# A change to a kernel

A Trainium2 kernel in Tile. Each change is traced through the code before it is run; then its result is given, and at the end why.

## The inputs

From the reference program:

~~~python
D_MODEL = 1024
BATCH = 1
SEQ = 512
DEPTH = 2
HEAD_DIM = 64
N_TOK_HEADS = 12
N_KV_HEADS = 3
GQA_GROUP = N_TOK_HEADS // N_KV_HEADS
N_MEM_HEADS = 4
N_MEM = 256
Q_W = N_TOK_HEADS * HEAD_DIM
KV_W = N_KV_HEADS * HEAD_DIM
QM_W = N_MEM_HEADS * HEAD_DIM
IN_W = Q_W + 2 * KV_W + QM_W
MIX_WIDTH = Q_W + QM_W
D_FF = -(-8 * D_MODEL // (3 * 256)) * 256
N_MIXERS = 3
BLOCK = 128
A_RADIUS = 128
C_GROUPS = ((128, 1), (512, 4), (2048, 16))
ROPE_THETA = 500000.0
ROPE_DIMS = HEAD_DIM // 4
AXIAL_THETA = 10000.0
GRID_W = 64
EPS = 1e-6
N_A = (DEPTH + 2) // N_MIXERS
N_B = (DEPTH + 1) // N_MIXERS
ATTN_SCALE = HEAD_DIM ** -0.5
kernel_name = 'hybrid_interleaved_window_axial_dilated_encoder'
_drawn_inputs = setup_inputs
def setup_inputs(seed: int = 0) -> dict:
    key = jax.random.key(seed)
    ks = jax.random.split(key, 14)
    nrm = jax.random.normal
    f32 = jnp.float32
    return {
        'x': nrm(ks[0], (BATCH, SEQ, D_MODEL), f32),
        'mem': nrm(ks[1], (BATCH, N_MEM, D_MODEL), f32),
        'mem_norm_g': 1.0 + 0.02 * nrm(ks[2], (D_MODEL,), f32),
        'w_in': nrm(ks[3], (DEPTH, D_MODEL, IN_W), f32) * D_MODEL ** -0.5,
        'w_mem_kv': nrm(ks[4], (DEPTH, D_MODEL, 2 * QM_W), f32) * D_MODEL ** -0.5,
        'w_o': nrm(ks[5], (DEPTH, MIX_WIDTH, D_MODEL), f32) * MIX_WIDTH ** -0.5,
        'g_mix_pre': 1.0 + 0.02 * nrm(ks[6], (DEPTH, D_MODEL), f32),
        'g_mix_post': 1.0 + 0.02 * nrm(ks[7], (DEPTH, D_MODEL), f32),
        'attn_sink': 0.5 * nrm(ks[8], (N_A, N_TOK_HEADS), f32),
        'qk_norm_g': 1.0 + 0.02 * nrm(ks[9], (N_B, 2, HEAD_DIM), f32),
        'w_gate_up': nrm(ks[10], (DEPTH, D_MODEL, 2 * D_FF), f32) * D_MODEL ** -0.5,
        'w_down': nrm(ks[11], (DEPTH, D_FF, D_MODEL), f32) * D_FF ** -0.5,
        'g_ffn_pre': 1.0 + 0.02 * nrm(ks[12], (DEPTH, D_MODEL), f32),
        'g_ffn_post': 1.0 + 0.02 * nrm(ks[13], (DEPTH, D_MODEL), f32),
    }
def setup_inputs(seed=0):
    import zlib
    import numpy as np
    out = dict(_drawn_inputs(seed))
    spreads = {}
    factors = {'mem_norm_g': 4.064,
     'attn_sink': 64.0,
     'qk_norm_g': 8.0,
     'g_ffn_pre': 2.764,
     'g_ffn_post': 3.769}
    for name, (base, spread) in spreads.items():
        noise = np.random.default_rng([zlib.crc32(name.encode()), seed]).standard_normal(out[name].shape)
        drawn = base * np.exp(spread * noise) if base else spread * noise
        out[name] = __import__('jax').numpy.asarray(drawn.astype(out[name].dtype))
    for name, factor in factors.items():
        out[name] = (out[name] * factor).astype(out[name].dtype)
    return out
~~~

## The kernel

This version passes the check below.

~~~python
from contextlib import ExitStack
import numpy as np
import concourse.bass as bass
from concourse import mybir
F32 = mybir.dt.float32
F32R = mybir.dt.float32r
AF = mybir.ActivationFunctionType
OP = mybir.AluOpType
AX = mybir.AxisListType
P = 128
S = 512
NT = S // P
D = 1024
KD = D // P
DEPTH = 2
NH = 12
NG = 3
NMH = 4
HD = 64
NMEM = 256
DFF = 2816
NF = DFF // P
EPS = 1e-6
LAG = 1.5
VLAG = 0.4
F0 = 0.3
F1 = 0.8
BIG = 1e37
def _unit_layout(w, k0, nk, c0, nc_):
    v = w[k0 * P:(k0 + nk) * P, c0:c0 + nc_].reshape(nk, P, nc_)
    return v.transpose(1, 0, 2).reshape(P, nk * nc_)
def _pack(w_in, w_mem_kv, w_o, w_gate_up, w_down):
    wkv = np.empty((DEPTH, 4, P, 768), np.float32)
    wq = np.empty((DEPTH, 4, 2, P, 1024), np.float32)
    wm = np.empty((DEPTH, 4, P, 1024), np.float32)
    wo = np.empty((DEPTH, 2, KD // 2, P, 1024), np.float32)
    wgu = np.empty((DEPTH, NF, 2, P, 1024), np.float32)
    wd = np.empty((DEPTH, 2, NF // 2, P, 1024), np.float32)
    for l in range(DEPTH):
        for u in range(4):
            wkv[l, u] = _unit_layout(w_in[l], 2 * u, 2, 768, 384)
            wm[l, u] = _unit_layout(w_mem_kv[l], 2 * u, 2, 0, 512)
        for c in range(4):
            c0 = 256 * c if c < 3 else 1152
            for u in range(2):
                wq[l, c, u] = _unit_layout(w_in[l], 4 * u, 4, c0, 256)
        for h in range(2):
            for u in range(KD // 2):
                wo[l, h, u] = _unit_layout(w_o[l], 2 * u, 2, 512 * h, 512)
            for u in range(NF // 2):
                wd[l, h, u] = _unit_layout(w_down[l], 2 * u, 2, 512 * h, 512)
        for f in range(NF):
            for b in range(2):
                wgu[l, f, b] = _unit_layout(w_gate_up[l], 0, KD, b * DFF + f * P, P)
    return dict(wkv=wkv, wq=wq, wm=wm, wo=wo, wgu=wgu, wd=wd)
def _tables():
    ident = np.eye(P, dtype=np.float32)
    r = np.arange(P)[:, None]
    c = np.arange(P)[None, :]
    mask = np.zeros((P, 3 * P), np.float32)
    mask[:, :P] = np.where(c >= r, 0.0, BIG)
    mask[:, 2 * P:] = np.where(c <= r, 0.0, BIG)
    def tab(pos, n, theta):
        e = (np.arange(0, n, 2, dtype=np.float32) / np.float32(n)).astype(np.float64)
        inv = (np.float64(theta) ** -e).astype(np.float32)
        ang = (pos.astype(np.float32)[:, None] * inv[None, :]).astype(np.float64)
        return np.cos(ang).astype(np.float32), np.sin(ang).astype(np.float32)
    pos = np.arange(S)
    ca, sa = tab(pos, 16, 500000.0)
    cr, sr = tab(pos // 64, 32, 10000.0)
    cc, sc = tab(pos % 64, 32, 10000.0)
    ta = np.stack([np.concatenate([ca, ca], 1), np.concatenate([-sa, sa], 1)])
    tb = np.stack([np.concatenate([cr, cr, cc, cc], 1), np.concatenate([-sr, sr, -sc, sc], 1)])
    ta = ta.reshape(2, NT, P, 16).transpose(2, 0, 1, 3).reshape(P, -1)
    tb = tb.reshape(2, NT, P, 64).transpose(2, 0, 1, 3).reshape(P, -1)
    return dict(ident=ident, mask=mask, ropea=np.ascontiguousarray(ta), ropeb=np.ascontiguousarray(tb))
def _rows(ap, n):
    return bass.AP(tensor=ap.tensor, offset=ap.offset, ap=[[0, P], [1, n]])
class Trunk:
    def __init__(self, tc, a):
        self.tc, self.nc, self.a = tc, tc.nc, a
    def pool(self, stack, name, side="left", **kw):
        return stack.enter_context(self.tc.tile_pool(name=name, bufs=1, side=side, reuse_waits="tile", **kw))
    def psum(self, stack, name):
        return stack.enter_context(self.tc.tile_pool(name=name, bufs=1, space=bass.MemoryType.PSUM,
                                                      reuse_waits="tile"))
    def unit(self, src):
        nc, n = self.nc, src.shape[-1]
        raw = self.wraw.tile([P, 1024], F32, tag="raw", name="raw", bufs=3)
        hi = self.whl.tile([P, 1024], F32R, tag="hi", name="whi", bufs=4)
        lo = self.whl.tile([P, 1024], F32R, tag="lo", name="wlo", bufs=4)
        nc.sync.dma_start(raw[:, :n], src)
        nc.scalar.activation(hi[:, :n], raw[:, :n], AF.Copy)
        nc.vector.tensor_sub(lo[:, :n], raw[:, :n], hi[:, :n].bitcast(F32))
        return hi, lo
    def mm3(self, out, lh, ll, rh, rl, first, last):
        mm = self.nc.tensor.matmul
        mm(out, lh, rh, start=first, stop=False)
        mm(out, lh, rl, start=False, stop=False)
        mm(out, ll, rh, start=False, stop=last)
    def split(self, hi, lo, src):
        self.nc.scalar.activation(hi, src, AF.Copy)
        self.nc.vector.tensor_sub(lo, src, hi.bitcast(F32))
    def rstd(self, r, ss, n):
        g = self.nc.gpsimd
        g.tensor_scalar(r, ss, 1.0 / n, EPS, op0=OP.mult, op1=OP.add)
        g.tensor_tensor(r, r, self.mhalf[:, :r.shape[1]], op=OP.pow)
    def norm_pool(self, stack):
        self.npool = self.pool(stack, "norm", side="right")
    def gain(self, src, tag):
        g = self.npool.tile([P, D], F32, tag=tag, name="gain", bufs=1)
        self.nc.scalar.dma_start(g, _rows(src, D))
        return g
    def pre_norm(self, xt, g, his, los, t, nq=4):
        nc = self.nc
        h = self.npool.tile([P, D], F32, tag="h", name="h", bufs=1)
        ss = self.small.tile([P, 1], F32, tag="ss", name="ss", bufs=4)
        r = self.small.tile([P, 1], F32, tag="r", name="r", bufs=4)
        nc.scalar.activation(h, xt, AF.Square, accum_out=ss)
        self.rstd(r, ss, D)
        nc.vector.scalar_tensor_tensor(h, xt, r, g, op0=OP.mult, op1=OP.mult)
        for b in range(2):
            tp = self.tps.tile([P, 4, P], F32, tag="t", name="tp", bufs=2)
            for k in range(4):
                nc.tensor.transpose(tp[:, k], h[:, (4 * b + k) * P:(4 * b + k + 1) * P], self.ident)
            k0 = 4 * b
            sl = (slice(None), slice(k0 % nq, k0 % nq + 4), slice(t * P, (t + 1) * P))
            self.split(his[k0 // nq][sl], los[k0 // nq][sl], tp)
    def new_hT(self):
        self.hT = [[self.hp.tile([P, 4, S], F32R, tag=f"h{q}{z}", name="hT", bufs=1) for q in range(2)]
                   for z in range(2)]
        return self.hT
    def hslice(self, z, k, c0, c1):
        return self.hT[z][k // 4][:, k % 4, c0:c1]
    def mk_tiles(self, pool):
        return dict(a=pool.tile([P, NMH, NMEM], F32R, name="kma", tag="kma"),
                    b=pool.tile([P, NMH, NMEM], F32R, name="kmb", tag="kmb"),
                    v=pool.tile([P, 2, NMH, P], F32R, name="vm", tag="vm"))
    def mem_kv(self, l, mk, mT, stage):
        nc = self.nc
        w = [self.unit(self.a["wm"][l, u]) for u in range(4)]
        for m in range(2):
            ps = self.aps.tile([P, 512], F32, tag="acc", name="ps", bufs=2)
            for k in range(KD):
                ms = (slice(None), k, slice(m * P, (m + 1) * P))
                c = slice((k % 2) * 512, (k % 2) * 512 + 512)
                self.mm3(ps, mT[0][ms], mT[1][ms], w[k // 2][0][:, c], w[k // 2][1][:, c], k == 0, k == KD - 1)
            kv = ps.rearrange("p (z h d) -> p z h d", z=2, d=HD)
            k2 = stage.tile([P, 4, P], F32R, tag="q2", name="k2", bufs=2)
            self.split(k2[:, :, :HD], k2[:, :, HD:], kv[:, 0])
            self.split(mk["v"][:, m, :, :HD], mk["v"][:, m, :, HD:], kv[:, 1])
            self.keys(k2, mk["a"], mk["b"], m, 4)
    def keys(self, k2, ka, kb, t, n):
        nc = self.nc
        tp = self.tps.tile([P, 4, P], F32, tag="t", name="tp", bufs=2)
        for h in range(n):
            nc.tensor.transpose(tp[:, h], k2[:, h].bitcast(F32), self.ident)
        c = slice(t * P, (t + 1) * P)
        nc.scalar.activation(ka[:, :, c], tp[:, :n], AF.Copy)
        nc.vector.tensor_copy(kb[:HD, :, c], tp[HD:, :n])
        nc.vector.tensor_copy(kb[HD:, :, c], tp[:HD, :n])
    def rope_a(self, x, t, n):
        v = self.nc.vector
        tmp = self.core.tile([P, 4, 16], F32, tag="rt", name="rt", bufs=2)
        cs, sn = self.ropet[:, 0, t], self.ropet[:, 1, t]
        v.tensor_mul(tmp[:, :n, 0:8], x[:, :n, 8:16], sn[:, None, 0:8].to_broadcast([P, n, 8]))
        v.tensor_mul(tmp[:, :n, 8:16], x[:, :n, 0:8], sn[:, None, 8:16].to_broadcast([P, n, 8]))
        v.tensor_mul(x[:, :n, 0:16], x[:, :n, 0:16], cs[:, None, :].to_broadcast([P, n, 16]))
        v.tensor_add(x[:, :n, 0:16], x[:, :n, 0:16], tmp[:, :n])
    def rope_b(self, x, t, n, z):
        nc = self.nc
        v = nc.vector
        tmp = self.core.tile([P, 4, HD], F32, tag="rt", name="rt", bufs=2)
        ss = self.small.tile([P, 4], F32, tag="ss4", name="ss4", bufs=2)
        nc.scalar.activation(tmp[:, :n], x[:, :n], AF.Square)
        v.tensor_reduce(ss[:, :n], tmp[:, :n], axis=AX.X, op=OP.add)
        r = self.small.tile([P, 4], F32, tag="r4", name="r4", bufs=2)
        self.rstd(r[:, :n], ss[:, :n], HD)
        v.tensor_mul(x[:, :n], x[:, :n], r[:, :n, None].to_broadcast([P, n, HD]))
        gc, gs = self.gt[:, z, 0, t], self.gt[:, z, 1, t]
        for b in range(2):
            for h in range(2):
                o = slice(32 * b + 16 * h, 32 * b + 16 * h + 16)
                i = slice(32 * b + 16 * (1 - h), 32 * b + 16 * (1 - h) + 16)
                v.tensor_mul(tmp[:, :n, o], x[:, :n, i], gs[:, None, o].to_broadcast([P, n, 16]))
        v.tensor_mul(x[:, :n], x[:, :n], gc[:, None, :].to_broadcast([P, n, HD]))
        v.tensor_add(x[:, :n], x[:, :n], tmp[:, :n])
    def rope(self, l, x, t, n, z):
        if l == 0:
            self.rope_a(x, t, n)
        else:
            self.rope_b(x, t, n, z)
    def kv_pieces(self, l):
        nc = self.nc
        self.ka = self.core.tile([P, NG, S], F32R, name="ka", tag="ka")
        self.kb = self.core.tile([P, NG, S], F32R, name="kb", tag="kb")
        self.vs = self.core.tile([P, NT, NG, P], F32R, name="vs", tag="vs")
        w = [self.unit(self.a["wkv"][l, u]) for u in range(4)]
        def prod(t, st, u):
            if u == 0:
                st["ps"] = self.aps.tile([P, 512], F32, tag="acc", name="ps", bufs=2)
            ps = st["ps"]
            for k in (2 * u, 2 * u + 1):
                c = slice((k % 2) * 384, (k % 2) * 384 + 384)
                self.mm3(ps[:, :384], self.hslice(0, k, t * P, t * P + P), self.hslice(1, k, t * P, t * P + P),
                         w[u][0][:, c], w[u][1][:, c], k == 0, k == KD - 1)
            if u == 3:
                kv = ps[:, :384].rearrange("p (z h d) -> p z h d", z=2, d=HD)
                self.split(self.vs[:, t, :, :HD], self.vs[:, t, :, HD:], kv[:, 1])
                kx = self.core.tile([P, 4, HD], F32, tag="qx", name="kx", bufs=3)
                nc.scalar.activation(kx[:, :NG], kv[:, 0], AF.Copy)
                self.rope(l, kx, t, NG, 1)
                st["k2"] = self.core.tile([P, 4, P], F32R, tag="q2", name="k2", bufs=3)
                self.split(st["k2"][:, :NG, :HD], st["k2"][:, :NG, HD:], kx[:, :NG])
        out = []
        for t in range(NT):
            st = {}
            out += [lambda t=t, st=st, u=u: prod(t, st, u) for u in range(4)]
            out.append((6, lambda t=t, st=st: self.keys(st["k2"], self.ka, self.kb, t, NG)))
        return out
    def q_pieces(self, l, c, qTs, lag):
        nc = self.nc
        w = []
        def prod(t, st, u):
            if not w:
                w.extend(self.unit(self.a["wq"][l, c, z]) for z in range(2))
                qTs[c] = self.core.tile([P, 4, S], F32R, tag="qT", name="qT", bufs=2)
            if u == 0:
                st["ps"] = self.aps.tile([P, 512], F32, tag="acc", name="ps", bufs=2)
            ps = st["ps"]
            for k in (2 * u, 2 * u + 1):
                cs = slice((k % 4) * 256, (k % 4) * 256 + 256)
                self.mm3(ps[:, :256], self.hslice(0, k, t * P, t * P + P), self.hslice(1, k, t * P, t * P + P),
                         w[k // 4][0][:, cs], w[k // 4][1][:, cs], k == 0, k == KD - 1)
            if u == 3:
                qx = self.core.tile([P, 4, HD], F32, tag="qx", name="qx", bufs=3)
                q = ps[:, :256].rearrange("p (h d) -> p h d", d=HD)
                if l == 1 and c < 3:
                    nc.scalar.activation(qx, q, AF.Copy)
                else:
                    nc.scalar.activation(qx, q, AF.Copy, scale=-(HD ** -0.5))
                if c < 3:
                    self.rope(l, qx, t, 4, 0)
                st["q2"] = self.core.tile([P, 4, P], F32R, tag="q2", name="q2", bufs=3)
                self.split(st["q2"][:, :, :HD], st["q2"][:, :, HD:], qx)
        def stage(t, st):
            tp = self.tps.tile([P, 4, P], F32, tag="t", name="tp", bufs=2)
            for h in range(4):
                nc.tensor.transpose(tp[:, h], st["q2"][:, h].bitcast(F32), self.ident)
            nc.scalar.activation(qTs[c][:, :, t * P:(t + 1) * P], tp, AF.Copy)
        out = []
        for t in range(NT):
            st = {}
            out += [lambda t=t, st=st, u=u: prod(t, st, u) for u in range(4)]
            out.append((lag, lambda t=t, st=st: stage(t, st)))
        return out
    def score(self, hd, i):
        nc = self.nc
        nk, sink = hd["nk"], hd["sink"]
        if i == 0:
            hd["rng"] = [(max(0, z - 1), min(NT, z + 2)) if sink is not None else (0, nk) for z in range(NT)]
            hd["nm"] = self.small.tile([P, 4], F32, tag="nm", name="nm", bufs=4)
            hd["den"] = self.small.tile([P, 4], F32, tag="den", name="den", bufs=4)
            hd["p"] = []
        nm, den = hd["nm"], hd["den"]
        k0, k1 = hd["rng"][i]
        n = (k1 - k0) * P
        s = self.aps.tile([P, 512], F32, tag="s", name="s", bufs=3)
        qi = hd["q"]()[:, i * P:(i + 1) * P]
        nc.tensor.matmul(s[:, :n], qi, hd["ka"][:, k0 * P:k1 * P], start=True, stop=False)
        nc.tensor.matmul(s[:, :n], qi, hd["kb"][:, k0 * P:k1 * P], start=False, stop=True)
        w = 3 * P if sink is not None else nk * P
        p = self.core.tile([P, w], F32, tag=f"p{nk}", name="p", bufs=self.pbufs[nk])
        src = s
        if sink is not None:
            off = (k0 - i + 1) * P
            nc.vector.tensor_tensor_reduce(p[:, :n], s[:, :n], self.mask[:, off:off + n], scale=1.0,
                                           scalar=self.nsink[:, sink:sink + 1], op0=OP.add, op1=OP.min,
                                           accum_out=nm[:, i:i + 1])
            src = p
        else:
            nc.vector.tensor_reduce(nm[:, i:i + 1], s[:, :n], axis=AX.X, op=OP.min)
        nc.scalar.activation(p[:, :n], src[:, :n], AF.Exp, bias=nm[:, i:i + 1], scale=-1.0,
                             accum_out=den[:, i:i + 1])
        hd["p"].append(p)
        if i < NT - 1:
            return
        rd = self.small.tile([P, 4], F32, tag="rd", name="rd", bufs=4)
        if sink is not None:
            es = self.small.tile([P, 4], F32, tag="es", name="es", bufs=3)
            nc.scalar.activation(es, nm, AF.Exp, bias=self.sink[:, sink:sink + 1], scale=1.0)
            nc.vector.tensor_add(den, den, es)
        nc.vector.reciprocal(rd, den)
        for z, (k0, k1) in enumerate(hd["rng"]):
            n = (k1 - k0) * P
            nc.gpsimd.tensor_scalar(hd["p"][z][:, :n], hd["p"][z][:, :n], rd[:, z:z + 1], 1.0, op0=OP.mult,
                                    op1=OP.mult)
    def turn(self, hd, j):
        nc = self.nc
        qs = [i for i in range(NT) if hd["rng"][i][0] <= j < hd["rng"][i][1]]
        m = len(qs)
        tp = self.tps.tile([P, 4, P], F32, tag="t", name="tp", bufs=2)
        for z, i in enumerate(qs):
            jj = j - hd["rng"][i][0]
            nc.tensor.transpose(tp[:, z], hd["p"][i][:, jj * P:(jj + 1) * P], self.ident)
        th = self.core.tile([P, 4, P], F32R, tag="th", name="th", bufs=4)
        tl = self.core.tile([P, 4, P], F32R, tag="tl", name="tl", bufs=4)
        self.split(th[:, :m], tl[:, :m], tp[:, :m])
        hd[j] = (qs[0] * P, (qs[-1] + 1) * P, th[:, :m].rearrange("p a b -> p (a b)"),
                 tl[:, :m].rearrange("p a b -> p (a b)"))
    def value(self, hd, j):
        nc = self.nc
        if j == 0:
            hd["o"] = self.aps.tile([P, S], F32, tag="pv", name="o", bufs=1)
        o, hg = hd["o"], hd["hg"]
        c0, c1, th, tl = hd[j]
        last = j == hd["nk"] - 1
        nc.tensor.matmul(o[:, c0:c1], hd["v"][j], th, start=(j == 0), stop=False, skip_group_check=True)
        nc.tensor.matmul(o[:, c0:c1], hd["v"][j], tl, start=False, stop=last, skip_group_check=True)
        if not last:
            return
        odd = hg % 2
        here = slice(HD, P) if odd else slice(0, HD)
        there = slice(0, HD) if odd else slice(HD, P)
        tmp = self.core.tile([P, S], F32, tag="tmp", name="tmp", bufs=2)
        nc.scalar.activation(tmp[here], o[there], AF.Copy)
        nc.vector.tensor_add(self.tok[here, hg // 2], o[here], tmp[here])
    def layer_consts(self, l):
        nc, a = self.nc, self.a
        if l == 0:
            self.mask = self.core.tile([P, 3 * P], F32, name="mask", tag="mask")
            nc.scalar.dma_start(self.mask, a["mask"])
            self.ropet = self.core.tile([P, 2, NT, 16], F32, name="ropet", tag="ropet")
            nc.scalar.dma_start(self.ropet.rearrange("p a t d -> p (a t d)"), a["ropea"])
            self.sink = self.core.tile([P, NH], F32, name="sink", tag="sink")
            self.nsink = self.core.tile([P, NH], F32, name="nsink", tag="nsink")
            nc.scalar.dma_start(self.sink, _rows(a["attn_sink"], NH))
            nc.vector.tensor_scalar(self.nsink, self.sink, -1.0, None, op0=OP.mult)
            return
        rt = self.core.tile([P, 2, NT, HD], F32, name="ropeb", tag="ropeb")
        nc.scalar.dma_start(rt.rearrange("p a t d -> p (a t d)"), a["ropeb"])
        g = self.core.tile([P, 2, HD], F32, name="qkg", tag="qkg")
        nc.scalar.dma_start(g.rearrange("p z d -> p (z d)"), _rows(a["qk_norm_g"], 2 * HD))
        self.gt = self.core.tile([P, 2, 2, NT, HD], F32, name="gt", tag="gt")
        for z, sc in ((0, -(HD ** -0.5)), (1, 1.0)):
            nc.vector.scalar_tensor_tensor(self.gt[:, z, 0], rt[:, 0], sc,
                                           g[:, z, None, :].to_broadcast([P, NT, HD]), op0=OP.mult, op1=OP.mult)
            for b in range(2):
                for h in range(2):
                    o = slice(32 * b + 16 * h, 32 * b + 16 * h + 16)
                    i = slice(32 * b + 16 * (1 - h), 32 * b + 16 * (1 - h) + 16)
                    nc.vector.scalar_tensor_tensor(self.gt[:, z, 1, :, o], rt[:, 1, :, o], sc,
                                                   g[:, z, None, i].to_broadcast([P, NT, 16]),
                                                   op0=OP.mult, op1=OP.mult)
    def mixer(self, l, mk):
        self.layer_consts(l)
        self.pbufs = {4: 12 if l == 0 else 10, 2: 6}
        qT, items = {}, []
        def lay(pieces, x0, x1):
            seq, late = [], []
            for f in pieces:
                if isinstance(f, tuple):
                    late.append([f[0], f[1]])
                    continue
                seq.append(f)
                for z in late:
                    z[0] -= 1
                while late and late[0][0] <= 0:
                    seq.append(late.pop(0)[1])
            seq += [f for _, f in late]
            for i, f in enumerate(seq):
                items.append((x0 + (x1 - x0) * i / len(seq), len(items), f))
        def heads():
            for hg in range(NH + NMH):
                c, h = divmod(hg, 4)
                hd = dict(hg=hg, q=lambda c=c, h=h: qT[c][:, h], sink=hg if l == 0 and c < 3 else None)
                if c < 3:
                    hd.update(nk=NT, ka=self.ka[:, c], kb=self.kb[:, c], v=[self.vs[:, j, c] for j in range(NT)])
                else:
                    hd.update(nk=2, ka=mk["a"][:, h], kb=mk["b"][:, h], v=[mk["v"][:, j, h] for j in range(2)])
                for i in range(NT):
                    items.append((hg + i / 4, len(items), lambda hd=hd, i=i: self.score(hd, i)))
                for j in range(hd["nk"]):
                    x = hg + LAG + j / hd["nk"]
                    items.append((x, len(items), lambda hd=hd, j=j: self.turn(hd, j)))
                    items.append((x + VLAG, len(items), lambda hd=hd, j=j: self.value(hd, j)))
        with self.tc.manual_schedule(engines={mybir.EngineType.PE}):
            lay(self.kv_pieces(l) + self.q_pieces(l, 0, qT, 6), -10, -0.5)
            for c in range(1, 4):
                lay(self.q_pieces(l, c, qT, 3), 4 * c - 4 - F0, 4 * c - F1)
            heads()
            for _, _, f in sorted(items, key=lambda z: z[:2]):
                f()
    def out_proj(self, get, nk, w, gpost, gpre, resid, dst):
        nc = self.nc
        gp = self.gain(gpost, "gpost")
        gn = self.gain(gpre, "gpre") if gpre is not None else None
        o0 = self.npool.tile([P, NT, 512], F32, tag="o0", name="o0", bufs=1)
        sq = self.npool.tile([P, 512], F32, tag="sq", name="sq", bufs=1)
        ss = self.small.tile([P, 2, NT], F32, tag="sso", name="sso", bufs=2)
        def prod(ps, u, k, t, wu):
            c = slice((k % 2) * 512, (k % 2) * 512 + 512)
            self.mm3(ps, get(0, k, t), get(1, k, t), wu[0][:, c], wu[1][:, c], k == 0, k == nk - 1)
        ps = [self.mps.tile([P, 512], F32, tag="mm", name="ps", bufs=6) for _ in range(NT)]
        for u in range(nk // 2):
            wu = self.unit(w[0, u])
            for t in range(NT):
                for k in (2 * u, 2 * u + 1):
                    prod(ps[t], u, k, t, wu)
        for t in range(NT):
            nc.vector.tensor_copy(o0[:, t], ps[t])
            nc.scalar.activation(sq, ps[t], AF.Square, accum_out=ss[:, 0, t:t + 1])
        ps = [self.mps.tile([P, 512], F32, tag="mm", name="ps", bufs=6) for _ in range(NT)]
        u0 = nk // 2 - 4
        for u in range(u0):
            wu = self.unit(w[1, u])
            for t in range(NT):
                for k in (2 * u, 2 * u + 1):
                    prod(ps[t], u, k, t, wu)
        tail = [self.unit(w[1, u]) for u in range(u0, nk // 2)]
        if gn is not None:
            self.new_hT()
        for t in range(NT):
            for u in range(u0, nk // 2):
                for k in (2 * u, 2 * u + 1):
                    prod(ps[t], u, k, t, tail[u - u0])
            xt = self.npool.tile([P, D], F32, tag="x", name="xt", bufs=2)
            nc.gpsimd.dma_start(xt, resid[t])
            nc.scalar.activation(sq, ps[t], AF.Square, accum_out=ss[:, 1, t:t + 1])
            r = self.small.tile([P, 1], F32, tag="ro", name="ro", bufs=4)
            nc.gpsimd.tensor_tensor(r, ss[:, 0, t:t + 1], ss[:, 1, t:t + 1], op=OP.add)
            self.rstd(r, r, D)
            y = self.npool.tile([P, D], F32, tag="y", name="y", bufs=2)
            nc.vector.scalar_tensor_tensor(y[:, :512], o0[:, t], r, gp[:, :512], op0=OP.mult, op1=OP.mult)
            nc.vector.scalar_tensor_tensor(y[:, 512:], ps[t], r, gp[:, 512:], op0=OP.mult, op1=OP.mult)
            nc.vector.tensor_add(y, y, xt)
            nc.gpsimd.dma_start(dst[t], y)
            if gn is not None:
                self.pre_norm(y, gn, self.hT[0], self.hT[1], t)
    def ffn(self, l, fpool):
        nc = self.nc
        F = [[fpool.tile([P, 2, S], F32R, tag=f"f{q}{z}", name="f", bufs=1) for q in range(NF // 2)]
             for z in range(2)]
        w = {}
        def gate_up(f, c0, c1, pg):
            for b in range(2):
                for k in range(KD):
                    s = slice(k * P, (k + 1) * P)
                    self.mm3(pg[b][:, c0:c1], w[f][b][0][:, s], w[f][b][1][:, s], self.hslice(0, k, c0, c1),
                             self.hslice(1, k, c0, c1), k == 0, k == KD - 1)
        def act(f, c0, c1, pg):
            sl = self.npool.tile([P, D], F32, tag="y", name="sl", bufs=2)
            nc.scalar.activation(sl[:, c0:c1], pg[0][:, c0:c1], AF.Silu)
            nc.vector.tensor_mul(sl[:, c0:c1], sl[:, c0:c1], pg[1][:, c0:c1])
            self.split(F[0][f // 2][:, f % 2, c0:c1], F[1][f // 2][:, f % 2, c0:c1], sl[:, c0:c1])
        def banks():
            return [self.mps.tile([P, 512], F32, tag="mm", name="pg", bufs=6) for _ in range(2)]
        def units(f):
            w[f] = [self.unit(self.a["wgu"][l, f, b]) for b in range(2)]
        pgs = []
        for f in range(2):
            units(f)
            pgs.append(banks())
            gate_up(f, 0, 256, pgs[f])
        for f in range(2):
            gate_up(f, 256, 512, pgs[f])
            act(f, 0, 512, pgs[f])
        for f in range(2, NF):
            units(f)
            pg = banks()
            gate_up(f, 0, 512, pg)
            act(f, 0, 512, pg)
        return lambda z, k, t: F[z][k // 2][:, k % 2, t * P:(t + 1) * P]
    def run(self):
        tc, nc, a = self.tc, self.nc, self.a
        with ExitStack() as top:
            glob = self.pool(top, "glob")
            self.small = self.pool(top, "small")
            self.wraw = self.pool(top, "wraw")
            self.whl = self.pool(top, "whl")
            self.hp = self.pool(top, "hT")
            self.tps = self.psum(top, "tps")
            dram = top.enter_context(tc.tile_pool(name="dram", bufs=1, space=bass.MemoryType.DRAM))
            xs = [[dram.tile([P, D], F32, name=f"x{i}{t}", tag=f"x{i}{t}") for t in range(NT)] for i in range(3)]
            spill = dict(a=dram.tile([P, NMH, NMEM], F32R, name="ska", tag="ska"),
                         b=dram.tile([P, NMH, NMEM], F32R, name="skb", tag="skb"),
                         v=dram.tile([P, 2, NMH, P], F32R, name="svm", tag="svm"))
            x0 = [a["x"][0, t * P:(t + 1) * P] for t in range(NT)]
            out = [a["out"][0, t * P:(t + 1) * P] for t in range(NT)]
            self.ident = glob.tile([P, P], F32, name="ident")
            nc.scalar.dma_start(self.ident, a["ident"])
            self.mhalf = glob.tile([P, 4], F32, name="mhalf")
            nc.gpsimd.memset(self.mhalf, -0.5)
            norm = ExitStack()
            self.norm_pool(norm)
            for l in range(DEPTH):
                mix = ExitStack()
                tokp = self.pool(mix, f"tok{l}")
                core = ExitStack()
                self.aps = self.psum(core, f"aps{l}")
                mkp = self.pool(core, f"mk{l}")
                mk = self.mk_tiles(mkp)
                if l == 0:
                    with ExitStack() as st:
                        tmp = self.pool(st, "memtmp")
                        mT = [tmp.tile([P, KD, NMEM], F32R, name=f"mT{z}") for z in range(2)]
                        mk1 = self.mk_tiles(tmp)
                        gm = self.gain(a["mem_norm_g"], "gpost")
                        for m in range(2):
                            xt = self.npool.tile([P, D], F32, tag="x", name="xt", bufs=2)
                            nc.sync.dma_start(xt, a["mem"][0, m * P:(m + 1) * P])
                            self.pre_norm(xt, gm, [mT[0]], [mT[1]], m, nq=KD)
                        self.mem_kv(0, mk, mT, tmp)
                        g0 = self.gain(a["g_mix_pre"][0], "gpre")
                        self.new_hT()
                        for t in range(NT):
                            xt = self.npool.tile([P, D], F32, tag="y", name="xt", bufs=2)
                            nc.sync.dma_start(xt, x0[t])
                            self.pre_norm(xt, g0, self.hT[0], self.hT[1], t)
                        self.mem_kv(1, mk1, mT, tmp)
                        for z in "abv":
                            nc.gpsimd.dma_start(spill[z], mk1[z])
                else:
                    for z in "abv":
                        nc.gpsimd.dma_start(mk[z], spill[z])
                norm.close()
                self.core = self.pool(core, f"core{l}")
                self.tok = tokp.tile([P, KD, S], F32, name="tok")
                self.mixer(l, mk)
                core.close()
                norm = ExitStack()
                self.norm_pool(norm)
                post = ExitStack()
                self.mps = self.psum(post, f"mps{l}")
                thp = self.pool(mix, f"tokhl{l}")
                tok = [[thp.tile([P, S], F32R, name=f"tok{k}{z}") for k in range(KD)] for z in range(2)]
                for k in range(KD):
                    self.split(tok[0][k], tok[1][k], self.tok[:, k])
                self.out_proj(lambda z, k, t: tok[z][k][:, t * P:(t + 1) * P], KD, a["wo"][l],
                              a["g_mix_post"][l], a["g_ffn_pre"][l], x0 if l == 0 else xs[1], xs[2 * l])
                mix.close()
                ff = ExitStack()
                fpool = self.pool(ff, f"f{l}")
                get = self.ffn(l, fpool)
                last = l == DEPTH - 1
                self.out_proj(get, NF, a["wd"][l], a["g_ffn_post"][l], None if last else a["g_mix_pre"][l + 1],
                              xs[2 * l], out if last else xs[1])
                ff.close()
                post.close()
            norm.close()
def kernel(x, mem, mem_norm_g, w_in, w_mem_kv, w_o, g_mix_pre, g_mix_post, attn_sink,
           qk_norm_g, w_gate_up, w_down, g_ffn_pre, g_ffn_post):
    import concourse.bacc as _bacc
    import concourse.tile as _tile
    from concourse.bass_utils import run_bass_kernel_spmd as _run
    arr = lambda v: np.ascontiguousarray(np.asarray(v))
    ins = dict(x=x, mem=mem, mem_norm_g=mem_norm_g, g_mix_pre=g_mix_pre, g_mix_post=g_mix_post,
               attn_sink=attn_sink, qk_norm_g=qk_norm_g, g_ffn_pre=g_ffn_pre, g_ffn_post=g_ffn_post)
    ins = {k: arr(v) for k, v in ins.items()}
    ins.update(_pack(*[arr(v) for v in (w_in, w_mem_kv, w_o, w_gate_up, w_down)]))
    ins.update(_tables())
    nc = _bacc.Bacc("TRN2", target_bir_lowering=False, num_devices=1)
    arrays, aps = {}, {}
    for name, v in ins.items():
        arrays[f"in_{name}_dram"] = v
        aps[name] = nc.dram_tensor(f"in_{name}_dram", v.shape, mybir.dt.from_np(v.dtype), kind="ExternalInput").ap()
    aps["out"] = nc.dram_tensor("out_0_dram", (1, S, D), F32, kind="ExternalOutput").ap()
    with _tile.TileContext(nc) as tc:
        Trunk(tc, aps).run()
    r = _run(nc, [arrays], core_ids=[0])
    return r.results[0]["out_0_dram"]
~~~

## The check

Each version is built for the chip and then run in the instruction-level simulator with its race detector on. The run must end, and the outputs must be finite and agree with the reference within bounds. A version can fail by a data race, a semaphore race, a deadlock, NaN or inf, wrong values, a read of memory that it has not written, or a refusal by the build. The simulator fills memory that was never written with NaN and refuses most reads of bytes that still belong to an earlier tile. Tile gives a tile its slot at its first write; tiles of one tag take their slots in the order in which the code first writes them, while other ready work may be reordered; a deadlock over slots is found when the kernel is built. The race detector takes semaphore waits and drains, with what follows from them, as order. Queue order serves between TensorE's matmuls and transposes, except in the row-tile case below; on another engine it does not order a compute instruction's write after an earlier compute instruction's read, whatever the distance. It also counts as data races, when nothing orders them, two engines on one PSUM bank and 32-partition quadrant, reads included; two matmuls from different row tiles of one tiling mode into one bank and quadrant; and two Pool instructions in which different Q7 cores both read or both write the same 16 partitions, the cores being counted from each operand's start partition. A wait on an engine's compute instruction covers its earlier compute instructions. Most reads of SBUF or PSUM bytes last written under another tensor's name are refused, padding included.

## Change 1, to the kernel above

~~~diff
--- before.py
+++ after.py
@@ -21,9 +21,9 @@
 DFF = 2816
 NF = DFF // P
 EPS = 1e-6
-LAG = 1.5
-VLAG = 0.4
-F0 = 0.3
+LAG = 2
+VLAG = 0.6
+F0 = 0.8
 F1 = 0.8
 BIG = 1e37
 def _unit_layout(w, k0, nk, c0, nc_):
~~~

### Trace

1. The diff has one hunk over four constants, three of which change.
   - `LAG` 1.5 → 2 moves every `turn` item (tags `t`, `th`, `tl`; reads of `p4`/`p2`).
   - `VLAG` 0.4 → 0.6 moves every `value` item (tag `pv`; release of `th`/`tl`).
   - `F0` 0.3 → 0.8 starts `q_pieces` for c = 1..3 earlier (tags `acc`, `qx`, `q2`, `qT`, `hi`, `lo`).
   - No shape, index, pool or `bufs` count changes.

2. What the numbers control: `for _, _, f in sorted(items, key=lambda z: z[:2]): f()` runs under `manual_schedule(engines={...PE})`. The sorted order is therefore the TensorE order, and also the order in which tiles of one tag are first written. Ties go to the item appended earlier, which is the lower head. ACT, DVE and Pool work may be reordered, but not across slots of one tag.

3. `F0`: c = 1 now runs over -0.8..3.2, overlapping the kv/q0 lay that ends at -0.5.
   - Do two open chains exhaust `acc`? Two interleaved chains need two tiles, and `bufs=2`.
   - Weights: q0 holds 2 of the 4 `hi` slots and q1 takes 2 once the wkv units are done.
   - `qT` with `bufs=2`: c = 2 runs 3.2..7.2 in 20 steps of 0.2. Its first `stage` comes after its first four prods and three more, near 4.6. The last score on qT[0] is at 3.75, so the slot is free. Closed.

4. `VLAG` with `th`/`tl` `bufs=4`: for nk = 4, turn j is at hg+2+j/4 and value j at hg+2.6+j/4. The next head's turn 0 at hg+3 reuses the slot that value 0 freed at hg+2.6; turn 1 at hg+3.25 follows value 1 at hg+2.85. For `pv` with one buffer, value 3 at hg+3.35 precedes the next head's value 0 at hg+3.6. Both hold.

5. `LAG` with `p4`: does layer 1's `bufs` of 10 suffice? Each turn reads all four p tiles, so head hg frees them at turn 3, hg+2.75.
   - Before that, scores hg, hg+1 and i = 0..2 of hg+2 have been issued: 11 tiles for 10 slots, so one Exp must wait.
   - TensorE waits only for a slot of `s` (`bufs=3`). One `s` tile is held, and turn 3 at hg+2.75 sorts ahead of that position's score. TensorE reaches turn 3, and the Exp proceeds.
   - Layer 0 has 12 slots. This tag is slowed in layer 1, not stopped.

6. `LAG` with `p2` (`{..., 2: 6}`), memory heads 12..15, nk = 2. Turns are at hg+2 and hg+2.5. `rng` is (0, 2) for all four i, so both turns read all four p tiles, and head 12's p tiles are freed only after turn 1 at 14.5. Layer 0 already reaches this. The TensorE order for these heads, other pieces aside, is:
   - 12.0–12.75: scores of head 12, p1..p4.
   - 13.0–13.25: head 13, p5 and p6; all six slots now taken.
   - 13.5, 13.75: scores for p7 and p8.
   - 14.0: turn 0 of head 12, then score for p9.
   - 14.25: score for p10.
   - 14.5: turn 1 of head 12.

7. Does the wait for p7 stay off TensorE, as in step 5? p7 is first written by `nc.scalar.activation(p[:, :n], src[:, :n], AF.Exp, ...)`, with `src = s` because `sink` is None. No `p2` slot is free before 14.5, so that Exp cannot run, and p8 and p9 are behind it in tag order. Their `s` tiles are still to be read by those Exps, so the three `s` slots are held by p7, p8 and p9.

8. The score for p10 at 14.25 first writes a fourth `s` tile with `nc.tensor.matmul(s[:, :n], qi, ...)`, and no slot is free. TensorE stops there, in front of 14.5. Turn 1 of head 12 cannot issue, so p1..p4 are never freed, p7's Exp never runs, and no `s` is released. The cycle is p7 Exp → turn 1 of head 12 → p10 score → release of `s` by p7 Exp.

9. Check against the earlier numbers: with 1.5, turn 1 of head 12 was at 14.0 and sorted before p9's score. Only p7 and p8 were held, in two of three `s` slots, so the old order had no such cycle. Reordering other engines cannot break the new one, since every edge is TensorE order, tag order or a data dependence.

10. Forecast: the cycle in steps 6 to 8 is certain in layer 0 and belongs to slot allocation, so the build should meet it before any value is computed. The other moved places hold.

Verdict before the run: it deadlocks (chance of passing: 4 in 100).

### Result

The version deadlocked.

~~~text
DeadlockException: Deadlock detected!
Tile whi_2718 (needed by I-2721, InstActivation from kernel.py::93) is waiting for a slot of tag 'hi' of pool 'whl' (bufs=4); all of that tag's slots are held by whi_2586, whi_2616, whi_2646, whi_2676.
Tile raw_2735 (needed by I-2738, InstDMACopy from kernel.py::92) is waiting for a slot of tag 'raw' (without tag= or offset=, a tile's tag is its name) of pool 'wraw' (bufs=3); all of that tag's slots are held by raw_2717, raw_2723, raw_2729.
Tile p_2327 (needed by I-2329, InstActivation from kernel.py::283) is waiting for a slot of tag 'p2' of pool 'core0' (bufs=6); all of that tag's slots are held by p_2218, p_2234, p_2253, p_2269, p_2292, p_2308.
Tile s_2373 (needed by I-2374, InstMatmult from kernel.py::270) is waiting for a slot of tag 's' (without tag= or offset=, a tile's tag is its name) of pool 'aps0' (bufs=3); all of that tag's slots are held by s_2324, s_2340, s_2365.
If the tiles on a line above must be live at the same time, raise bufs= for their tag or give some of them another tag.
  line 568, in kernel: with _tile.TileContext(nc) as tc:
~~~

## Trying a fix

Steps 6 to 8 found this fault: `p_2327` is p7, waiting on six held `p2` slots; `s_2373` is p10's score, facing three held `s` slots. The `LAG` line set it off. A seventh `p2` slot breaks the cycle without touching the full PSUM.

~~~diff
--- before.py
+++ after.py
@@ -355,5 +355,5 @@
     def mixer(self, l, mk):
         self.layer_consts(l)
-        self.pbufs = {4: 12 if l == 0 else 10, 2: 6}
+        self.pbufs = {4: 12 if l == 0 else 10, 2: 7}
         qT, items = {}, []
         def lay(pieces, x0, x1):
~~~

With seven slots p7's Exp runs, so p8, p9 and p10 hold the three `s` slots and TensorE reaches turn 1 at 14.5, which ties with p11's score but was appended earlier. Head 13 repeats this at 15.5 with p12 to p14. The cost is 1 KiB per partition; layer 1, the fuller, comes to about 204 KiB of roughly 208, so it should fit. The risks are that narrow space margin and a fault hidden behind the first. Chance of passing: 88 in 100.

The patched version passed the check.

The run confirms that seven `p2` slots cure the fault with `LAG`, `VLAG` and `F0` kept; it was not on a chip. No order is added, and the patch gives up only 1 KiB per partition in each layer's core pool. The forecast's 204 KiB is proven only as far as that the pools fit. A smaller `LAG` would also serve, at the cost of part of the change. A fourth `s` slot has no PSUM bank left.

## Why change 1 failed

The rule comes from the code and the message. Under `manual_schedule`, TensorE follows the sorted keys and cannot pass a score that lacks an `s` slot. Of the scores issued before the last turn that frees a head's `p` tiles, those whose `p` tiles no earlier turn has freed may therefore number at most the `p` slots plus the `s` slots. For memory heads that bound was nine. Before the change, turn 1 came behind eight scores, which left one `s` slot spare.

On a chip. The build stops while the instructions are being ordered, so no program exists and nothing reaches a chip.

The trace in hindsight. Steps 6 to 8 decided it, and both full tags in them are in the message. The run of the patched version adds the part that the deadlock had hidden: with `LAG = 2` kept, layer 1 also builds and gives right values, including the `p4` count of step 5, where eleven tiles meet ten slots. The moves of `F0` and `VLAG` in steps 3 and 4 passed with it, though none was tested alone. The trace did not foresee the `hi` and `raw` lines. They went with the cycle, so they were likely a backlog of later weight loads and not a second fault.

To carry over. When a lag in a fixed TensorE order changes, count for each head the scores issued before the last turn that frees its `p` tiles, and leave out those whose `p` tiles an earlier turn has freed. The count must not exceed the `p` slots plus the `s` slots that can hold waiting scores.
